# A change to a kernel

A Trainium2 kernel in Tile for eight cores. Each change is traced through the code before it is run; then its result is given, and at the end why.

## The inputs

From the reference program:

~~~python
D_MODEL = 1024
BATCH = 1
SEQ = 1024
DEPTH = 1
N_META = 16
EPS = 1e-6
D_FF = 2816
CHUNK = 64
A_DK = 128
A_DV = 128
A_HEADS = D_MODEL // A_DV
A_CONV = 4
A_WK = A_HEADS * A_DK
A_WV = A_HEADS * A_DV
B_N = 64
B_HEADS = D_MODEL // B_N
B_W = B_HEADS * B_N
W_LORA = 64
AA_LORA = 64
G_LORA = 160
B_GN_EPS = B_N * 1e-5
B_COLS = 3 * B_W + W_LORA + AA_LORA + G_LORA
IN_SIZES = (A_WK, A_WK, A_WV, A_WV, A_HEADS, A_HEADS, B_COLS, D_MODEL, D_MODEL)
IN_TOTAL = sum(IN_SIZES)
kernel_name = "meta_macaron_deltanet_rwkv7_hybrid"
~~~

The reference program's inputs, by name, type and shape, before any split over the cores:

~~~text
x: bfloat16 [1, 1024, 1024]
meta_tokens: bfloat16 [16, 1024]
ffn1_norm: bfloat16 [1, 1024]
ffn1_w_gu: bfloat16 [1, 1024, 5632]
ffn1_w_down: bfloat16 [1, 2816, 1024]
mix_norm: bfloat16 [1, 1024]
w_in: bfloat16 [1, 1024, 9520]
a_conv_w: bfloat16 [1, 4, 3072]
a_log_rate: bfloat16 [1, 8]
a_dt_bias: bfloat16 [1, 8]
a_out_norm: bfloat16 [1, 128]
b_shift_mu: bfloat16 [1, 3360]
b_w0: bfloat16 [1, 1024]
b_w_up: bfloat16 [1, 64, 1024]
b_a0: bfloat16 [1, 1024]
b_a_up: bfloat16 [1, 64, 1024]
b_g_up: bfloat16 [1, 160, 1024]
b_k_k: bfloat16 [1, 1024]
b_k_a: bfloat16 [1, 1024]
b_r_k: bfloat16 [1, 16, 64]
b_ln_gain: bfloat16 [1, 1024]
b_ln_bias: bfloat16 [1, 1024]
w_out: bfloat16 [1, 1024, 1024]
ffn2_norm: bfloat16 [1, 1024]
ffn2_w_gu: bfloat16 [1, 1024, 5632]
ffn2_w_down: bfloat16 [1, 2816, 1024]
final_norm: bfloat16 [1024]
~~~

## The kernel

This version passes the check below. Parts that the changes do not touch are left out, as marked.

~~~python
import math
from contextlib import ExitStack
import concourse.bass as bass
from concourse import mybir
from concourse.kernels.custom_comms import mesh
F = mybir.dt.float32
B = mybir.dt.bfloat16
A = mybir.AluOpType
AF = mybir.ActivationFunctionType
G8 = [list(range(8))]
ALL = ("core_a", "core_b", "hbm")
P = 128
S = 1152
NB = 9
GR = [(64, 384), (448, 384), (832, 320)]
NPRE = 3
C0 = -0.5 * math.exp(-0.5)
def input_shard_spec():
    s1 = (None, ALL)
    return {
        "x": (None, ALL, None),
        "meta_tokens": (ALL, None),
# ... lines 23 to 37 left out
def kernel(tc, ins, outs):
    nc = tc.nc
    V, ACT, PE, PL, SP = nc.vector, nc.scalar, nc.tensor, nc.gpsimd, nc.sync
    with ExitStack() as top:
# ... lines 42 to 45 left out
        cnt = [0]
        def ps(shape, dt=F, name=None):
            cnt[0] += 1
            return psp.tile(shape, dt, name=name or f"ps{cnt[0]}", tag="ps")
        def copy(i, out, in_):
            if i % 2 == 0:
                ACT.activation(out, in_, AF.Copy)
            else:
                V.tensor_copy(out, in_)
        pid = SP.partition_id()
        gpid = PL.partition_id()
        xt = cst.tile([P, 1024], B, name="xt")
        mt = cst.tile([2, 1024], B, name="mt")
        ACT.dma_start(out=xt[:], in_=ins["x"][0, :, :])
        ACT.dma_start(out=mt[:], in_=ins["meta_tokens"][:, :])
        prow = cst.tile([24, P], B, name="prow")
        rows = {}
        for i, nm in enumerate(("ffn1_norm", "mix_norm", "ffn2_norm")):
            ACT.dma_start(out=prow[8 * i : 8 * i + 8, :], in_=ins[nm][0, :].rearrange("(k p) -> k p", p=P))
            rows[nm] = 8 * i
        idb = cst.tile([P, P], B, name="idb")
        ones = cst.tile([P, P], B, name="ones")
        bones = cst.tile([P, P], B, name="bones")
        onf = cst.tile([1, 8], F, name="onf")
# ... lines 70 to 75 left out
        msk = cst.tile([P, 2, P], B, name="msk")
# ... lines 77 to 79 left out
        lvm = cst.tile([P, 6, P], B, name="lvm")
        for li in range(6):
# ... lines 82 to 87 left out
        rst = cst.tile([P, S], B, name="rst")
        V.memset(rst[:], 1.0)
        V.memset(rst[:].rearrange("p (c t) -> p c t", t=64)[:, :, 0:1], 0.0)
        NR = 30
        prow2 = cst.tile([NR, P], B, name="prow2")
        V.memset(prow2[:], 0.0)
        r0 = 0
        def prow_load(key, n, src, w=P):
            nonlocal r0
            PL.dma_start(out=prow2[r0 : r0 + n, 0:w], in_=src)
            rows[key] = r0
            r0 += n
# ... lines 100 to 105 left out
        for nm in ("b_w0", "b_a0", "b_k_k", "b_k_a", "b_ln_gain", "b_ln_bias"):
# ... lines 107 to 110 left out
        sc2 = cst.tile([P, 2], B, name="sc2")
        PL.dma_start(out=sc2[:, 0:1], in_=ins["a_log_rate"][0:1, 0:1].to_broadcast([P, 1]))
        PL.dma_start(out=sc2[:, 1:2], in_=ins["a_dt_bias"][0:1, 0:1].to_broadcast([P, 1]))
        fng = cst.tile([P, 1024], B, name="fng")
        selc = cst.tile([48, 2], B, name="selc")
        sel = cst.tile([48, 2, P], B, name="sel")
        with nc.allow_non_contiguous_dma(reason="one-hot columns"):
            for j in range(2):
                PL.dma_start(out=selc[:, j : j + 1], in_=idb[0:48, bass.ds(gpid + 32 + 8 * j, 1)])
        def col(key, j=0, n=P):
            if key in ("ffn1_norm", "mix_norm", "ffn2_norm"):
                return pcn[0:n, rows[key] + j : rows[key] + j + 1]
            return pc[0:n, rows[key] + j : rows[key] + j + 1]
        epsc = cst.tile([P, 4], F, name="epsc")
# ... lines 125 to 127 left out
        hT = cst.tile([P, 8, 130], F, name="hT")
        def norm_T(pool, src, gkey, n, out):
            sq = pool.tile([P, 8, n], B, name=f"sq{gkey}")
            ACT.activation(sq[:], src, AF.Square)
            pss = ps([P, n])
            for k in range(8):
                PE.matmul(pss[:], ones[:], sq[:, k, :], start=(k == 0), stop=(k == 7))
            rs = pool.tile([P, n], F, name=f"rs{gkey}")
            ACT.activation(rs[:], pss[:], AF.Abs_reciprocal_sqrt, bias=epsc[:, 0:1], scale=1.0 / 1024)
            for k in range(8):
                V.scalar_tensor_tensor(out[:, k, :], src[:, k, :], col(gkey, k), rs[:], A.mult, A.mult)
        def ffn_load(j, pool, wgu, which):
            t = pool.tile([P, 8, 512], B, name=f"{which}w{j}", tag=f"w{j}")
            for h in range(2):
                i = SP.dma_start(
                    out=t[:, :, 256 * h : 256 * h + 256],
                    in_=wgu[0, :, 2816 * h + 256 * j : 2816 * h + 256 * j + 256].rearrange("(k p) n -> p k n", p=P),
                )
                if gate_after:
                    nosync(i, gate_after[0], sync=True)
            return t
        def ffn_load_d(j, pool, wdn, which, tag):
            n = min(4, 22 - 4 * j)
            d = pool.tile([P, 4, 1024], B, name=f"{which}d{j}", tag=f"{tag}{j}")
            for h in range(0, n, 2):
                SP.dma_start(out=d[:, h : h + 2, :], in_=wdn[0, 512 * j + 128 * h : 512 * j + 128 * h + 256, :].rearrange("(k p) n -> p k n", p=P))
            return d
        gate_after = []
        def nosync(a, b, sync=False):
            tc.add_manual_dep(
                a.ins,
                b.ins.name,
                mybir.DependencyInfo(mybir.DependencyClass.Sync if sync else mybir.DependencyClass.NoSync, mybir.DependencyReason.DATA),
                reason="order",
            )
        def gate_up(pool, uT, n, wt, hm):
            for j in range(11):
# ... lines 165 to 172 left out
                sg = pool.tile([P, 2, n], B, name=f"sg{j}", tag="sg", bufs=2)
# ... lines 174 to 176 left out
        with tc.sbuf_pool(name="f1", bufs=1) as f1:
# ... lines 178 to 189 left out
            pcn = cst.tile([P, 24], F, name="pcn")
            V.tensor_copy(pcn[:], ptp[:])
            uT = f1.tile([P, 8, 130], B, name="uT1")
            norm_T(f1, hT[:], "ffn1_norm", 130, uT)
            hm = f1.tile([P, 22, 130], B, name="hm1")
# ... lines 195 to 209 left out
            u2 = cst.tile([P, 8, 130], B, name="u2")
            norm_T(f1, hT[:], "mix_norm", 130, u2)
            ev = rp.tile([P, 8, 8, 130], B, name="ev")
            evl = rp.tile([P, 8, 3, 130], B, name="evl")
            mesh.tile_mesh_allgather_device(tc, ev[:], u2[:], "R p k t -> S p R k t", replica_groups=G8)
            lo = cst.tile([P, 3, 130], B, name="lo")
# ... lines 216 to 224 left out
            with tc.issue_after(mlo.ins), tc.issue_after(clo.ins), tc.issue_after(qlo.ins):
                selcf = cst.tile([48, 2], F, name="selcf")
# ... lines 227 to 231 left out
                pc = cst.tile([P, NR], F, name="pc")
                V.tensor_copy(pc[:], ptp[:])
                sc2f = cst.tile([P, 2], F, name="sc2f")
                V.tensor_copy(sc2f[:], sc2[:])
                nrate = cst.tile([P, 1], F, name="nrate")
# ... lines 237 to 239 left out
                hw0 = cst.tile([P, 6], F, name="hw0")
# ... lines 241 to 244 left out
        merged = cst.tile([P, 1024], B, name="merged")
        mall = cst.tile([P, 8, P], B, name="mall")
        def open_right():
            rgt.close()
            p = top.enter_context(tc.sbuf_pool(name="rq", bufs=1, side="right", reuse_waits="tile"))
            wo = p.tile([P, 8, 1024], B, name="wo")
            i = SP.dma_start(out=wo[:], in_=ins["w_out"][0, :, :].rearrange("(k p) n -> p k n", p=P))
            nosync(i, gate_after[0], sync=True)
            return p, wo, [ffn_load(j, p, ins["ffn2_w_gu"], "f2") for j in range(NPRE)]
# ... lines 254 to 257 left out
        with tc.sbuf_pool(name="f2", bufs=1, reuse_waits="tile") as f2:
# ... lines 259 to 268 left out
            u3 = f2.tile([P, 8, P], B, name="u3")
            h2 = hT[:, :, 0:128]
            norm_T(f2, h2, "ffn2_norm", 128, u3)
            idf = f2.tile([P, P], F, name="idf")
            V.tensor_copy(idf[:], idb[:])
            htok = f2.tile([P, 1024], F, name="htok")
# ... lines 275 to 279 left out
            hm = f2.tile([P, 22, P], B, name="hm2")
# ... lines 281 to 285 left out
            ss = f2.tile([P, 2], F, name="ss")
            junk = f2.tile([P, 1024], B, name="junk")
# ... lines 288 to 291 left out
            st = f2.tile([P, 1], F, name="st")
            V.tensor_tensor(st[:], ss[:, 0:1], ss[:, 1:2], A.add)
            rs = f2.tile([P, 1], F, name="rsf")
            ACT.activation(rs[:], st[:], AF.Abs_reciprocal_sqrt, bias=epsc[:, 0:1], scale=1.0 / 1024)
            fin = f2.tile([P, 1024], B, name="fin")
            V.scalar_tensor_tensor(fin[:], htok[:], rs[:], fng[:], A.mult, A.mult)
            for h in range(2):
                fall = f2.tile([P, 8, 512], B, name=f"fall{h}", tag=f"w{5 + h}")
                mesh.tile_mesh_allgather_device(tc, fall[:], fin[:, 512 * h : 512 * h + 512], "R p f -> S p R f", replica_groups=G8)
                (SP if h else ACT).dma_start(
                    out=outs[0][0, :, 512 * h : 512 * h + 512].rearrange("(r p) f -> p r f", p=P), in_=fall[:]
                )
class Sched:
    def __init__(self, banks=8):
        self.free = banks
        self.ev = set()
    def rel(self, n=1):
        self.free += n
    def done(self, *names):
        self.ev.update(names)
    def run(self, tasks):
        live = [[t, 0] for t in tasks]
        while live:
            moved = False
            for e in list(live):
                r = e[1]
                if isinstance(r, tuple):
                    if not all(x in self.ev for x in r):
                        continue
                elif r > self.free:
                    continue
                else:
                    self.free -= r
                moved = True
                try:
                    e[1] = next(e[0])
                except StopIteration:
                    live.remove(e)
            assert moved, [(t[0].__name__, t[1], self.free) for t in live]
def mix(tc, nc, ins, mx, ps, copy, g):
    V, ACT, PE, PL, SP = nc.vector, nc.scalar, nc.tensor, nc.gpsimd, nc.sync
    idb, ones, bones, msk, lvm, rst, sel, onf = (g[k] for k in ("idb", "ones", "bones", "msk", "lvm", "rst", "sel", "onf"))
    col, hw0, epsc, nrate, dtb = (g[k] for k in ("col", "hw0", "epsc", "nrate", "dtb"))
    merged, win, lup, ev, evl, nosync = (g[k] for k in ("merged", "win", "lup", "ev", "evl", "nosync"))
    eps6, eq6, epsg = epsc[:, 0:1], epsc[:, 1:2], epsc[:, 2:3]
    NBUF_B, NBUF_F = 34, 12
    sc = Sched()
    rel, done = sc.rel, sc.done
    T = K()
    def tb(name, shape=None):
        return mx.tile(shape or [P, S], B, name=name, tag="b", bufs=NBUF_B)
    def tf(name, shape=None, dt=F):
        return mx.tile(shape or [P, S], dt, name=name, tag="f", bufs=NBUF_F)
    def blk(t, b):
        return t[:, 128 * b : 128 * b + 128]
    def d3(t):
        return t[:].rearrange("p (b t) -> p b t", t=P)
    R64 = slice(64, S)
    X_ = slice(128, S)
    cc = [0]
    def evac(out, in_):
        cc[0] += 1
        copy(cc[0], out, in_)
    phases = {"p": [], "s": [], "r": [], "e": [], "q": []}
    before = {"s": "p", "r": "s", "e": "r", "q": "e"}
    def act(ph, *a, **kw):
        i = ACT.activation(*a, **kw)
        if ph in before:
            for o in phases[before[ph]]:
                nosync(i, o)
            later = list(phases)[list(phases).index(ph) + 1 :]
            assert not any(phases[x] for x in later), (ph, later)
        phases[ph].append(i)
        return i
    def zero64(t, n=P):
        PL.memset(t[0:n, 0:64], 0.0)
    def bcast(m, n, k=NB):
        return m.unsqueeze(1).to_broadcast([P, n, P])
    def chunked(t, cols=R64):
        return t[:, cols].rearrange("p (c t) -> p c t", t=64)
    def proj(m0, mn, put):
        for i in range(3):
            yield 1
            p = ps([P, 384], name=f"pj{m0}_{i}")
            for k in range(8):
                lt = win[:, k, m0 : m0 + mn]
                if i < 2:
                    mm = PE.matmul(p[0:mn, :], lt, ev[:, 3 * i : 3 * i + 3, k, 0:128], start=(k == 0), stop=(k == 7))
                else:
                    PE.matmul(p[0:mn, 0:256], lt, ev[:, 6:8, k, 0:128], start=(k == 0), stop=(k == 7), skip_group_check=True)
                    PE.matmul(p[0:mn, 256:272], lt, ev[:, 0:8, k, 128:130], start=False, stop=(k == 7), skip_group_check=True)
            if not g["gate_after"]:
                g["gate_after"].append(mm)
            yield 0
            if i < 2:
                put(p[0:mn, :], slice(128 + 384 * i, 512 + 384 * i))
            else:
                put(p[0:mn, 0:256], slice(896, 1152))
                put(p[0:mn, 256:272], slice(112, 128))
            rel()
    def raw(name, m0):
        t = tb(name)
        PL.memset(t[:, 0:112], 0.0)
        def put(src, cols):
            evac(t[:, cols], src)
        yield from proj(m0, P, put)
        return t
    def diag(name, c, n=P):
        d = mx.tile([P, P], B, name=name, tag="dg", bufs=8)
        V.tensor_scalar(d[0:n, 0:n], idb[0:n, 0:n], c, None, A.mult)
        return d
    def rwkv_proj(nm, m, j):
        rw = yield from raw("raw_" + nm, 128 * m)
        d = tb("d_" + nm)
        PL.tensor_tensor(d[:, R64], rw[:, 63 : S - 1], rw[:, R64], A.subtract)
        t = tb("s_" + nm)
        zero64(t)
        V.scalar_tensor_tensor(t[:, R64], d[:, R64], col(f"mu{j}"), rw[:, R64], A.mult, A.add)
        setattr(T, "s_" + nm, t)
        done("s_" + nm)
    def conv(nm, j, rw):
        t = tb("s_" + nm)
        zero64(t)
        dgs = [diag(f"cw{nm}_{i}", col(f"cw{j}", i)) for i in range(4)]
        for c0, cn in GR:
            yield 1
            p = ps([P, 384])
            for i in range(4):
                PE.matmul(p[:, 0:cn], dgs[i][:], rw[:, c0 - 3 + i : c0 - 3 + i + cn], start=(i == 0), stop=(i == 3))
            yield 0
            act("s", t[:, c0 : c0 + cn], p[:, 0:cn], AF.Silu)
            rel()
        setattr(T, "s_" + nm, t)
        done("s_" + nm)
    def conv_task(nm, j):
        yield ("raw_" + nm,)
        yield from conv(nm, j, getattr(T, "raw_" + nm))
    def proj_stream():
        for nm, m in (("ak", 1), ("aq", 0), ("av", 2)):
            setattr(T, "raw_" + nm, (yield from raw("raw_" + nm, 128 * m)))
            done("raw_" + nm)
        for nm, m, j in (("bk", 5, 1), ("r", 4, 0), ("bv", 6, 2)):
            yield from rwkv_proj(nm, m, j)
        for nm, m in (("z", 3), ("ga", 7), ("gb", 8)):
            t = tb("raw_" + nm)
            def put(src, cols, t=t):
                if cols.start >= 128:
                    evac(t[:, cols], src)
            yield from proj(128 * m, P, put)
            setattr(T, "raw_" + nm, t)
        T.ret = g["open_right"]()
        done("gates_raw")
    def raw_lo(name, j, mn=P):
        t = tb(name)
        V.memset(t[0:mn, 0:112], 0.0)
        V.tensor_copy(t[0:mn, X_].rearrange("p (r t) -> p r t", t=P), evl[0:mn, :, j, 0:128])
        V.tensor_copy(t[0:mn, 112:128].rearrange("p (r t) -> p r t", t=2), evl[0:mn, :, j, 128:130])
        return t
    def shift(rw, key, j, dst, n=P):
        d1 = diag(f"dm{key}{j}", col(key, j, n), n)
        d2 = mx.tile([P, P], B, name=f"dn{key}{j}", tag="dg", bufs=8)
        V.tensor_scalar(d2[0:n, 0:n], d1[0:n, 0:n], -1.0, None, A.mult)
        for c0, cn in GR:
            yield 1
            p = ps([P, 384])
            PE.matmul(p[0:n, 0:cn], idb[0:n, 0:n], rw[0:n, c0 : c0 + cn], start=True, stop=False)
            PE.matmul(p[0:n, 0:cn], d2[0:n, 0:n], rw[0:n, c0 : c0 + cn], start=False, stop=False)
            PE.matmul(p[0:n, 0:cn], d1[0:n, 0:n], rw[0:n, c0 - 1 : c0 - 1 + cn], start=False, stop=True)
            yield 0
            dst(p[:, 0:cn], slice(c0, c0 + cn))
            rel()
    def lora():
        raw_lA = raw_lo("raw_lA", 0)
        raw_g1 = raw_lo("raw_g1", 2, 48)
        raw_g0 = raw_lo("raw_g0", 1)
        beta = tb("beta")
        rl = tf("rl")
        for c0, cn in GR:
            cs = slice(c0, c0 + cn)
            yield 2
            p = ps([P, 384])
            PE.matmul(p[:, 0:cn], sel[:, 0, :], raw_g1[0:48, cs], start=True, stop=True)
            p2 = ps([P, 384])
            PE.matmul(p2[:, 0:cn], sel[:, 1, :], raw_g1[0:48, cs], start=True, stop=True)
            yield 0
            act("s", beta[:, cs], p[:, 0:cn], AF.Tanh, scale=0.5)
            act("p", rl[:, cs], p2[:, 0:cn], AF.Softplus, bias=dtb)
            rel(2)
        V.tensor_scalar(beta[:, R64], beta[:, R64], 0.5, 0.5, A.mult, A.add)
        T.beta, T.rl = beta, rl
        lA = tb("lA")
        def put_lA(p, cs):
            act("s", lA[0:64, cs], p[0:64, :], AF.Tanh)
            V.tensor_copy(lA[64:128, cs], p[64:128, :])
        yield from shift(raw_lA, "mu3", 0, put_lA)
        tw = tf("tw")
        ta = tb("ta")
        for c0, cn in GR:
            cs = slice(c0, c0 + cn)
            yield 2
            p = ps([P, 384])
            PE.matmul(p[:, 0:cn], lup[0:64, 0, :], lA[0:64, cs], start=True, stop=True)
            p2 = ps([P, 384])
            PE.matmul(p2[:, 0:cn], lup[64:128, 0, :], lA[64:128, cs], start=True, stop=True)
            yield 0
            act("s", tw[:, cs], p[:, 0:cn], AF.Tanh, bias=hw0[:, 0:1], scale=0.5)
            act("s", ta[:, cs], p2[:, 0:cn], AF.Tanh, bias=hw0[:, 1:2], scale=0.5)
            rel(2)
        T.tw, T.ta = tw, ta
        done("lora")
        sg0 = tb("sg0")
        yield from shift(raw_g0, "mu3", 1, lambda p, cs: act("s", sg0[:, cs], p, AF.Tanh, scale=0.5))
        sg1 = tb("sg1")
        PL.memset(sg1[:], 0.0)
        yield from shift(raw_g1, "mu5", 0, lambda p, cs: act("s", sg1[0:32, cs], p[0:32, :], AF.Tanh, scale=0.5), 32)
        V.tensor_scalar(sg0[:, R64], sg0[:, R64], 0.5, 0.5, A.mult, A.add)
        V.tensor_scalar(sg1[0:32, R64], sg1[0:32, R64], 0.5, 0.5, A.mult, A.add)
        gate = tb("gate")
        for c0, cn in GR:
            cs = slice(c0, c0 + cn)
            yield 1
            p = ps([P, 384])
            PE.matmul(p[:, 0:cn], lup[:, 1, :], sg0[:, cs], start=True, stop=False)
            PE.matmul(p[:, 0:cn], lup[:, 2, :], sg1[:, cs], start=False, stop=True)
            yield 0
            evac(gate[:, cs], p[:, 0:cn])
            rel()
        T.gate = gate
        done("gate")
    def inv_norm(src, om, eps_col, scale, cols, name, ph="r"):
        sq = tb(name + "_sq")
        ACT.activation(sq[:, cols], src[:, cols], AF.Square)
        out = tb(name + "_r")
        grs = GR if cols.start == 64 else [(128, 512), (640, 512)]
        for c0, cn in grs:
            yield 1
            p = ps([P, 512])
            PE.matmul(p[:, 0:cn], om, sq[:, c0 : c0 + cn], start=True, stop=True)
            yield 0
            act(ph, out[:, c0 : c0 + cn], p[:, 0:cn], AF.Abs_reciprocal_sqrt, bias=eps_col, scale=scale)
            rel()
        return out
    def tail_exp(cum, name, scale):
        d = tf(name + "_d")
        V.tensor_tensor(chunked(d), chunked(cum)[:, :, 63:64].to_broadcast([P, 17, 64]), chunked(cum), A.subtract)
        e = tb(name + "_e")
        act("e", e[:, R64], d[:, R64], AF.Exp, scale=scale)
        return e
    def prod(name, a, b, eng=None):
        t = tb(name)
        zero64(t)
        (eng or V).tensor_tensor(t[:, R64], a[:, R64], b[:, R64], A.mult)
        return t
    G3 = ((0, 3), (3, 3), (6, 3))
    G5 = ((0, 5), (5, 4))
    def transp(src, name):
        t = tb(name, [P, NB, P])
        for b0, bn in G5:
            yield 1
            p = ps([P, 8, P], B)
            for i in range(bn):
                PE.transpose(p[:, i, :], src(b0 + i), idb[:])
            yield 0
            V.tensor_copy(t[:, b0 : b0 + bn, :], p[:, 0:bn, :])
            rel()
        return t
    S_ALL = ("gate", "s_ak", "s_aq", "s_av")
    nr = []
    def norm_done(x):
        nr.append(x)
        done(x)
        if len(nr) == 3:
            done("R")
    def kk_norm():
        yield S_ALL + ("s_bk",)
        kk = tb("kk")
        zero64(kk)
        V.tensor_scalar(kk[:, R64], T.s_bk[:, R64], col("b_k_k"), None, A.mult)
        kr = yield from inv_norm(kk, bones[:], eps6, 1.0, R64, "kk")
        V.tensor_tensor(kk[:, R64], kk[:, R64], kr[:, R64], A.mult)
        T.kk = kk
        norm_done("kk")
    def dk_norm():
        yield S_ALL
        kr = yield from inv_norm(T.s_ak, ones[:], eps6, 1.0, R64, "dk")
        T.kh = prod("kh", T.s_ak, kr)
        T.kb = prod("kb", T.kh, T.beta)
        norm_done("dk")
    def dq_norm():
        yield S_ALL
        qr = yield from inv_norm(T.s_aq, ones[:], eq6, 128.0, R64, "dq")
        T.qh = prod("qh", T.s_aq, qr)
        norm_done("dq")
    def rwkv_ops():
# ... lines 586 to 588 left out
        H = tf("H")
# ... lines 590 to 597 left out
        rL = mx.tile([P, 18], F, name="rL")
        act("e", rL[:, 1:18], chunked(H)[:, :, 63], AF.Exp, scale=C0)
        T.rL = rL
# ... lines 601 to 609 left out
        AR = tf("AR", [P, NB, 2, P], B)
# ... lines 611 to 621 left out
        T.AR, T.Bt = AR, Bt
        done("AR")
        Kt = prod("Kt", k2, rN)
        T.Kt = Kt
# ... lines 626 to 629 left out
        T.Bht = yield from transp(lambda b: blk(Bh, b), "Bht")
        T.Kht = yield from transp(lambda b: blk(Kh, b), "Kht")
# ... lines 632 to 634 left out
        T.rkb = rkb
        yield ("s_bv",)
        T.Vt = yield from transp(lambda b: blk(T.s_bv, b), "Vt")
        RH = tf("RH", [P, NB, 2, P], B)
        for b0, bn in G5:
# ... lines 640 to 646 left out
        T.RH = RH
        yield ("MK",)
        for b0, bn in G3:
# ... lines 650 to 658 left out
    T.NR, T.MK = {}, {}
    def rwkv_mats(h, kind):
        yield ("AR", "Kt")
        hp = slice(64 * h, 64 * h + 64)
        dst = tf(f"{kind}{h}", [P, NB, 2, P], B)
        lt = T.Bt if kind == "NR" else T.Kt
        for b0 in range(0, NB, 2):
            bn = min(2, NB - b0)
            yield 1
            p = ps([P, 2, 2, P])
            for i in range(bn):
                PE.matmul(p[:, i, :, :], blk(lt[hp, :], b0 + i), T.AR[hp, b0 + i, :, :], start=True, stop=True)
            yield 0
            V.tensor_tensor(dst[:, b0 : b0 + bn, :, :], p[:, 0:bn, :, :], msk[:].unsqueeze(1).to_broadcast([P, bn, 2, P]), A.mult)
            rel()
        (T.NR if kind == "NR" else T.MK)[h] = dst
        done(f"{kind}{h}")
        if kind == "MK" and len(T.MK) == 2:
            done("MK")
    def delta_ops():
        yield ("lora",)
        rl = T.rl
# ... lines 681 to 690 left out
        ccol = mx.tile([P, 16], F, name="ccol")
# ... lines 692 to 708 left out
        eL = mx.tile([P, 18], F, name="eL")
        act("e", eL[:, 1:18], chunked(Cc)[:, :, 63], AF.Exp, scale=nrate[:])
        T.eL = eL
        NT = tb("dNT", [P, NB, P])
        for b0, bn in G3:
            yield 1
            p = ps([P, 4, P])
            for i in range(bn):
                PE.matmul(p[:, i, :], blk(kh, b0 + i), blk(kb, b0 + i), start=True, stop=True)
            yield 0
            V.tensor_tensor(NT[:, b0 : b0 + bn, :], p[:, 0:bn, :], d3(Ds)[:, b0 : b0 + bn, :], A.mult)
            rel()
        T.NTd = NT
        done("NTd")
        aT = tb("daT", [P, NB, P])
        for b0, bn in G3:
            yield 1
            p = ps([P, 4, P])
# ... lines 727 to 729 left out
            V.tensor_tensor(aT[:, b0 : b0 + bn, :], p[:, 0:bn, :], d3(Di)[:, b0 : b0 + bn, :], A.mult)
            rel()
        T.aT = aT
        vb = prod("vb", T.s_av, T.beta)
        kbg = prod("kbg", kb, eG)
        ktl = prod("ktl", kh, eT)
        T.qg = prod("qg", qh, eG, PL)
        T.vbt = yield from transp(lambda b: blk(vb, b), "vbt")
        T.kbt = yield from transp(lambda b: blk(kbg, b), "kbt")
        T.ktt = yield from transp(lambda b: blk(ktl, b), "ktt")
        done("dops")
    T.XT = {}
    def inv_prep(h, nt):
        yield ((f"NR{h}",) if h < 2 else ("NTd",))
        NT = nt()
        XT = tb(f"T{h}_0", [P, NB, P])
        V.tensor_tensor(XT[:], NT, bcast(lvm[:, 0, :], NB), A.mult)
        V.tensor_tensor(XT[:], XT[:], bcast(idb[:], NB), A.add)
        T.XT[h, 0] = XT
        T.XT[h, 0, "X"] = tb(f"X{h}_0", [P, NB, P])
        done(f"inv{h}")
        for li in range(1, 6):
            CT = tb(f"C{h}_{li}", [P, NB, P])
            (V if (li == 1 or h == 2) else PL).tensor_tensor(CT[:], NT, bcast(lvm[:, li, :], NB), A.mult)
            T.XT[h, li] = tb(f"T{h}_{li}", [P, NB, P])
            T.XT[h, li, "Y"] = tb(f"Y{h}_{li}", [P, NB, P])
            T.XT[h, li, "C"] = CT
            if li < 5:
                T.XT[h, li, "X"] = tb(f"X{h}_{li}", [P, NB, P])
            done(f"inv{h}_{li}")
            yield (f"inv{h}_{li - 1}_a",) if li > 1 else 0
    cnt = {}
    def inv_task(h, b0, bn):
        bs = slice(b0, b0 + bn)
        yield (f"inv{h}",)
        def back(li):
            XT, X = T.XT[h, li], T.XT[h, li, "X"]
            yield 1
            p = ps([P, 8, P], B)
            for i in range(bn):
                PE.transpose(p[:, i, :], XT[:, b0 + i, :], idb[:])
            yield 0
            copy(li, X[:, bs, :], p[:, 0:bn, :])
            rel()
        yield from back(0)
        for li in range(1, 6):
            yield (f"inv{h}_{li}",)
            CT, Y, X, XT, XT2 = T.XT[h, li, "C"], T.XT[h, li, "Y"], T.XT[h, li - 1, "X"], T.XT[h, li - 1], T.XT[h, li]
            yield 1
            p = ps([P, 4, P])
            for i in range(bn):
                PE.matmul(p[:, i, :], CT[:, b0 + i, :], X[:, b0 + i, :], start=True, stop=True)
            yield 0
            copy(0, Y[:, bs, :], p[:, 0:bn, :])
            rel()
            yield 1
            p = ps([P, 4, P])
            for i in range(bn):
                PE.matmul(p[:, i, :], Y[:, b0 + i, :], XT[:, b0 + i, :], start=True, stop=True)
            yield 0
            V.tensor_tensor(XT2[:, bs, :], p[:, 0:bn, :], XT[:, bs, :], A.add)
            rel()
            if li < 5:
                yield from back(li)
            key = f"inv{h}_{li}_a"
            cnt[key] = cnt.get(key, 0) + 1
            done(key) if li < 5 else None
            if cnt[key] == 3:
                done(f"TT{h}") if li == 5 else None
    def gates():
        yield ("gates_raw", "R")
        zt = tb("zt")
        act("e", zt[:, X_], T.raw_z[:, X_], AF.Tanh, scale=0.5)
        act("e", T.raw_ga[:, X_], T.raw_ga[:, X_], AF.Tanh, scale=0.5)
        act("e", T.raw_gb[:, X_], T.raw_gb[:, X_], AF.Tanh, scale=0.5)
        yield 0
        PL.tensor_scalar(zt[:, X_], zt[:, X_], 0.5, 0.5, A.mult, A.add)
        PL.tensor_tensor(T.raw_z[:, X_], T.raw_z[:, X_], zt[:, X_], A.mult)
        PL.tensor_scalar(T.raw_ga[:, X_], T.raw_ga[:, X_], 0.5, 0.5, A.mult, A.add)
        PL.tensor_tensor(T.raw_z[:, X_], T.raw_z[:, X_], T.raw_ga[:, X_], A.mult)
        PL.tensor_scalar(T.raw_gb[:, X_], T.raw_gb[:, X_], 0.5, 0.5, A.mult, A.add)
        PL.tensor_tensor(T.raw_gb[:, X_], T.raw_gb[:, X_], T.gate[:, X_], A.mult)
        done("gates")
    def rwkv_post():
        UW = tf("UW", [P, NB, 2, P], B)
        yield ("TT0", "TT1", "RH")
        for b0 in range(0, NB, 2):
            bn = min(2, NB - b0)
            yield 1
            p = ps([P, 2, 2, P])
            for i in range(bn):
                for h in range(2):
                    PE.matmul(p[:, i, h, :], T.XT[h, 5][:, b0 + i, :], T.RH[:, b0 + i, h, :], start=True, stop=True)
            yield 0
            copy(0, UW[:, b0 : b0 + bn, :, :], p[:, 0:bn, :, :])
            rel()
        T.UW = UW
        done("UW")
        T.rPT = tf("rPT", [P, 18, P], B)
        T.rQ = tf("rQ", [P, 18, P], B)
        PL.memset(T.rPT[:], 0.0)
        PL.memset(T.rQ[:], 0.0)
        for c in range(1, 17):
            b, hf = c // 2, c % 2
            tp = slice(64 * hf, 64 * hf + 64)
            yield 1
            pP = ps([P, 2, 64])
            for h in range(2):
                hp = slice(64 * h, 64 * h + 64)
                if c > 1:
                    PE.matmul(pP[hp, 0, :], UW[tp, b, h, 64:128], T.Bht[tp, b, hp], start=True, stop=True)
                PE.matmul(pP[hp, 1, :], T.Bht[tp, b, hp], UW[tp, b, h, 0:64], start=True, stop=False, skip_group_check=True)
                PE.matmul(pP[hp, 1, :], T.Kht[tp, b, hp], T.Vt[tp, b, hp], start=False, stop=True, skip_group_check=True)
            yield 0
            for h in range(2):
                hp = slice(64 * h, 64 * h + 64)
                if c > 1:
                    V.scalar_tensor_tensor(T.rPT[hp, c, hp], idb[hp, hp], T.rL[hp, c : c + 1], pP[hp, 0, :], A.mult, A.add)
                ACT.activation(T.rQ[hp, c, hp], pP[hp, 1, :], AF.Copy)
            rel()
            done(f"rPQ{c}")
    def chain(tag):
        yield (tag + "PQ1",)
        Xs = tf(tag + "Xs", [P, 18, P], B)
        PT, Q = getattr(T, tag + "PT"), getattr(T, tag + "Q")
        setattr(T, tag + "X", Xs)
        V.tensor_copy(Xs[:, 2, :], Q[:, 1, :])
        done(f"{tag}X2")
        for c in range(2, 17):
            yield (f"{tag}PQ{c}",)
            yield 1
            p = ps([P, P])
            PE.matmul(p[:], PT[:, c, :], Xs[:, c, :], start=True, stop=True)
            yield 0
            V.tensor_tensor(Xs[:, c + 1, :], p[:], Q[:, c, :], A.add)
            rel()
            done(f"{tag}X{c + 1}")
    def rwkv_out():
        yield ("UW",)
        RW = tb("RW")
        for q in range(2):
            yield 1
            p = ps([P, 4, P])
            for i in range(4):
                b = 1 + 4 * q + i
                for h in range(2):
                    PE.matmul(p[64 * h : 64 * h + 64, i, :], T.UW[:, b, h, 64:128], T.NR[h][:, b, 1, :], start=True, stop=True)
            yield 0
            V.tensor_tensor(d3(RW)[:, 1 + 4 * q : 5 + 4 * q, :], p[:], T.AR[:, 1 + 4 * q : 5 + 4 * q, 1, :], A.add)
            rel()
        y = tb("y")
        for b in range(1, 9):
            yield (f"rX{2 * b + 1}",)
            yield 1
            p = ps([P, P])
            for i in range(2):
                c = 2 * b + i
                PE.matmul(p[:, 64 * i : 64 * i + 64], T.rX[:, c, :], RW[:, 64 * c : 64 * c + 64], start=(i == 0), stop=False, skip_group_check=True)
            for h in range(2):
                hp = slice(64 * h, 64 * h + 64)
                PE.matmul(p[hp, :], T.UW[:, b, h, 0:64], T.NR[h][:, b, 1, :], start=False, stop=False, skip_group_check=True)
                PE.matmul(p[hp, :], T.Vt[:, b, hp], T.MK[h][:, b, 1, :], start=False, stop=True, skip_group_check=True)
            yield 0
            copy(0, blk(y, b), p[:])
            rel()
        yc = tb("yc")
        bon = tb("bon")
        for c0, cn in ((128, 512), (640, 512)):
            cs = slice(c0, c0 + cn)
            yield 2
            p = ps([P, 512])
            PE.matmul(p[:], bones[:], y[:, cs], start=True, stop=True)
            p2 = ps([P, 512])
            PE.matmul(p2[:], bones[:], T.rkb[:, cs], start=True, stop=True)
            yield 0
            V.scalar_tensor_tensor(yc[:, cs], p[:], -1.0 / 64, y[:, cs], A.mult, A.add)
            V.tensor_tensor(bon[:, cs], p2[:], T.s_bv[:, cs], A.mult)
            rel(2)
        yield ("dops", "gates", "AR")
        yr = yield from inv_norm(yc, bones[:], epsg, 1.0 / 64, X_, "y", "q")
        V.tensor_tensor(yc[:, X_], yc[:, X_], yr[:, X_], A.mult)
        V.tensor_scalar(yc[:, X_], yc[:, X_], col("b_ln_gain"), col("b_ln_bias"), A.mult, A.add)
        V.tensor_tensor(yc[:, X_], yc[:, X_], bon[:, X_], A.add)
        yield ("gates",)
        V.tensor_tensor(yc[:, X_], yc[:, X_], T.raw_gb[:, X_], A.mult)
        T.yo = yc
        done("yo")
    def delta_post():
        yield ("TT2", "dops")
        U = tb("dU", [P, NB, P])
        W = tb("dW", [P, NB, P])
        TT = T.XT[2, 5]
        for b0, bn in G3:
            for rhs, dst in ((T.vbt, U), (T.kbt, W)):
                yield 1
                p = ps([P, 4, P])
                for i in range(bn):
                    PE.matmul(p[:, i, :], TT[:, b0 + i, :], rhs[:, b0 + i, :], start=True, stop=True)
                yield 0
                evac(dst[:, b0 : b0 + bn, :], p[:, 0:bn, :])
                rel()
        T.U, T.W = U, W
        done("dUW")
        T.dPT = tf("dPT", [P, 18, P], B)
        T.dQ = tf("dQ", [P, 18, P], B)
        for c in range(1, 17):
            b, hf = c // 2, c % 2
            tp = slice(64 * hf, 64 * hf + 64)
            yield 1
            pP = ps([P, 2, P])
            if c > 1:
                PE.matmul(pP[:, 0, :], W[tp, b, :], T.ktt[tp, b, :], start=True, stop=True)
            PE.matmul(pP[:, 1, :], T.ktt[tp, b, :], U[tp, b, :], start=True, stop=True)
            yield 0
            if c > 1:
                V.scalar_tensor_tensor(T.dPT[:, c, :], idb[:], T.eL[:, c : c + 1], pP[:, 0, :], A.mult, A.subtract)
            ACT.activation(T.dQ[:, c, :], pP[:, 1, :], AF.Copy)
            rel()
            done(f"dPQ{c}")
    def delta_out():
        yield ("dUW",)
        QW = tb("QW")
        for q in range(2):
            yield 1
            p = ps([P, 4, P])
            for i in range(4):
                b = 1 + 4 * q + i
                PE.matmul(p[:, i, :], T.W[:, b, :], T.aT[:, b, :], start=True, stop=True)
            yield 0
            V.tensor_tensor(d3(QW)[:, 1 + 4 * q : 5 + 4 * q, :], d3(T.qg)[:, 1 + 4 * q : 5 + 4 * q, :], p[:], A.subtract)
            rel()
        o = tb("o")
        for b in range(1, 9):
            yield (f"dX{2 * b + 1}",)
            yield 1
            p = ps([P, P])
            for i in range(2):
                c = 2 * b + i
                PE.matmul(p[:, 64 * i : 64 * i + 64], T.dX[:, c, :], QW[:, 64 * c : 64 * c + 64], start=(i == 0), stop=False, skip_group_check=True)
            PE.matmul(p[:], T.U[:, b, :], T.aT[:, b, :], start=False, stop=True, skip_group_check=True)
            yield 0
            copy(0, blk(o, b), p[:])
            rel()
        yield ("dops", "gates", "AR")
        orr = yield from inv_norm(o, ones[:], eps6, 1.0 / 128, X_, "o", "q")
        V.tensor_tensor(o[:, X_], o[:, X_], orr[:, X_], A.mult)
        yield ("gates",)
        V.scalar_tensor_tensor(o[:, X_], o[:, X_], col("a_out_norm"), T.raw_z[:, X_], A.mult, A.mult)
        yield ("yo",)
        V.tensor_tensor(merged[:], o[:, X_], T.yo[:, X_], A.add)
    sc.run(
        [chain("r"), chain("d"), lora(), conv_task("ak", 1), conv_task("aq", 0), conv_task("av", 2), proj_stream(), rwkv_ops(), delta_ops()]
        + [kk_norm(), dk_norm(), dq_norm()]
        + [inv_prep(2, lambda: T.NTd[:]), inv_prep(0, lambda: T.NR[0][:, :, 0, :]), inv_prep(1, lambda: T.NR[1][:, :, 0, :])]
        + [inv_task(h, b0, bn) for b0, bn in G3 for h in (2, 0, 1)]
        + [rwkv_mats(0, "NR"), rwkv_mats(1, "NR"), rwkv_mats(0, "MK"), rwkv_mats(1, "MK"), gates()]
        + [rwkv_post(), delta_post(), rwkv_out(), delta_out()]
    )
    return T.ret
def load_win(nc, ins, rp, pid):
    win = rp.tile([P, 8, 1456], B, name="win")
    w = ins["w_in"]
    offs = [0, 1024, 2048, 3072, 4112, 5136, 6160, 7472, 8496]
    order = [5, 4, 6, 1, 0, 2, 3, 7, 8]
    def wload(dst, n, off):
        nc.sync.dma_start(out=win[:, :, dst : dst + n], in_=w[0, :, off].rearrange("(k p) n -> p k n", p=P))
    wload(1152, 288, slice(7184, 7472))
    wload(1440, 16, slice(4096, 4112))
    for m in order:
        wload(128 * m, 128, bass.ds(pid * 128 + offs[m], 128))
    lup = rp.tile([P, 3, P], B, name="lup")
    nc.vector.memset(lup[:], 0.0)
    nc.sync.dma_start(out=lup[0:64, 0, :], in_=ins["b_w_up"][0, :, :])
    nc.sync.dma_start(out=lup[64:128, 0, :], in_=ins["b_a_up"][0, :, :])
    nc.sync.dma_start(out=lup[:, 1, :], in_=ins["b_g_up"][0, 0:128, :])
    nc.sync.dma_start(out=lup[0:32, 2, :], in_=ins["b_g_up"][0, 128:160, :])
    return win, lup
~~~

## The check

Each version is built for the chip and then run in the instruction-level simulator with its race detector on. The run must end, and the outputs must be finite and agree with the reference within bounds. A version can fail by a data race, a semaphore race, a deadlock, NaN or inf, wrong values, a read of memory that it has not written, or a refusal by the build. The simulator fills memory that was never written with NaN and refuses most reads of bytes that still belong to an earlier tile. Tile gives a tile its slot at its first write; tiles of one tag take their slots in the order in which the code first writes them, while other ready work may be reordered; a deadlock over slots is found when the kernel is built.

## Change 1, to the kernel above

~~~diff
--- before.py
+++ after.py
@@ -312,22 +312,20 @@
     def run(self, tasks):
         live = [[t, 0] for t in tasks]
         while live:
-            moved = False
-            for e in list(live):
+            for e in live:
                 r = e[1]
                 if isinstance(r, tuple):
-                    if not all(x in self.ev for x in r):
-                        continue
-                elif r > self.free:
-                    continue
-                else:
+                    if all(x in self.ev for x in r):
+                        break
+                elif r <= self.free:
                     self.free -= r
-                moved = True
-                try:
-                    e[1] = next(e[0])
-                except StopIteration:
-                    live.remove(e)
-            assert moved, [(t[0].__name__, t[1], self.free) for t in live]
+                    break
+            else:
+                raise AssertionError([(t[0].__name__, t[1], self.free) for t in live])
+            try:
+                e[1] = next(e[0])
+            except StopIteration:
+                live.remove(e)
 def mix(tc, nc, ins, mx, ps, copy, g):
     V, ACT, PE, PL, SP = nc.vector, nc.scalar, nc.tensor, nc.gpsimd, nc.sync
     idb, ones, bones, msk, lvm, rst, sel, onf = (g[k] for k in ("idb", "ones", "bones", "msk", "lvm", "rst", "sel", "onf"))
@@ -359,8 +357,8 @@
         if ph in before:
             for o in phases[before[ph]]:
                 nosync(i, o)
-            later = list(phases)[list(phases).index(ph) + 1 :]
-            assert not any(phases[x] for x in later), (ph, later)
+        later = list(phases)[list(phases).index(ph) + 1 :]
+        assert not any(phases[x] for x in later), (ph, later)
         phases[ph].append(i)
         return i
     def zero64(t, n=P):
@@ -403,7 +401,7 @@
     def rwkv_proj(nm, m, j):
         rw = yield from raw("raw_" + nm, 128 * m)
         d = tb("d_" + nm)
-        PL.tensor_tensor(d[:, R64], rw[:, 63 : S - 1], rw[:, R64], A.subtract)
+        (V if nm == "bk" else PL).tensor_tensor(d[:, R64], rw[:, 63 : S - 1], rw[:, R64], A.subtract)
         t = tb("s_" + nm)
         zero64(t)
         V.scalar_tensor_tensor(t[:, R64], d[:, R64], col(f"mu{j}"), rw[:, R64], A.mult, A.add)
@@ -413,25 +411,37 @@
         t = tb("s_" + nm)
         zero64(t)
         dgs = [diag(f"cw{nm}_{i}", col(f"cw{j}", i)) for i in range(4)]
+        if nm == "av":
+            for d in dgs:
+                V.tensor_scalar(d[:], d[:], 0.5, None, A.mult)
+            yield ("R",)
         for c0, cn in GR:
             yield 1
             p = ps([P, 384])
             for i in range(4):
                 PE.matmul(p[:, 0:cn], dgs[i][:], rw[:, c0 - 3 + i : c0 - 3 + i + cn], start=(i == 0), stop=(i == 3))
             yield 0
-            act("s", t[:, c0 : c0 + cn], p[:, 0:cn], AF.Silu)
+            if nm == "av":
+                act("e", t[:, c0 : c0 + cn], p[:, 0:cn], AF.Tanh)
+                V.scalar_tensor_tensor(t[:, c0 : c0 + cn], t[:, c0 : c0 + cn], 1.0, p[:, 0:cn], A.add, A.mult)
+            else:
+                act("s", t[:, c0 : c0 + cn], p[:, 0:cn], AF.Silu)
             rel()
         setattr(T, "s_" + nm, t)
         done("s_" + nm)
     def conv_task(nm, j):
         yield ("raw_" + nm,)
         yield from conv(nm, j, getattr(T, "raw_" + nm))
+    def proj_a(nm, m):
+        setattr(T, "raw_" + nm, (yield from raw("raw_" + nm, 128 * m)))
+        done("raw_" + nm)
     def proj_stream():
-        for nm, m in (("ak", 1), ("aq", 0), ("av", 2)):
-            setattr(T, "raw_" + nm, (yield from raw("raw_" + nm, 128 * m)))
-            done("raw_" + nm)
-        for nm, m, j in (("bk", 5, 1), ("r", 4, 0), ("bv", 6, 2)):
-            yield from rwkv_proj(nm, m, j)
+        yield from proj_a("ak", 1)
+        yield from rwkv_proj("bk", 5, 1)
+        yield from proj_a("aq", 0)
+        yield from rwkv_proj("r", 4, 0)
+        yield from proj_a("av", 2)
+        yield from rwkv_proj("bv", 6, 2)
         for nm, m in (("z", 3), ("ga", 7), ("gb", 8)):
             t = tb("raw_" + nm)
             def put(src, cols, t=t):
@@ -466,17 +476,18 @@
         raw_g0 = raw_lo("raw_g0", 1)
         beta = tb("beta")
         rl = tf("rl")
-        for c0, cn in GR:
-            cs = slice(c0, c0 + cn)
-            yield 2
-            p = ps([P, 384])
-            PE.matmul(p[:, 0:cn], sel[:, 0, :], raw_g1[0:48, cs], start=True, stop=True)
-            p2 = ps([P, 384])
-            PE.matmul(p2[:, 0:cn], sel[:, 1, :], raw_g1[0:48, cs], start=True, stop=True)
-            yield 0
-            act("s", beta[:, cs], p[:, 0:cn], AF.Tanh, scale=0.5)
-            act("p", rl[:, cs], p2[:, 0:cn], AF.Softplus, bias=dtb)
-            rel(2)
+        for j in (1, 0):
+            for c0, cn in GR:
+                cs = slice(c0, c0 + cn)
+                yield 1
+                p = ps([P, 384])
+                PE.matmul(p[:, 0:cn], sel[:, j, :], raw_g1[0:48, cs], start=True, stop=True)
+                yield 0
+                if j:
+                    act("p", rl[:, cs], p[:, 0:cn], AF.Softplus, bias=dtb)
+                else:
+                    act("s", beta[:, cs], p[:, 0:cn], AF.Tanh, scale=0.5)
+                rel()
         V.tensor_scalar(beta[:, R64], beta[:, R64], 0.5, 0.5, A.mult, A.add)
         T.beta, T.rl = beta, rl
         lA = tb("lA")
@@ -499,11 +510,15 @@
             rel(2)
         T.tw, T.ta = tw, ta
         done("lora")
+        T.raw_g0, T.raw_g1 = raw_g0, raw_g1
+    def glora():
+        yield ("R",)
+        raw_g0, raw_g1 = T.raw_g0, T.raw_g1
         sg0 = tb("sg0")
-        yield from shift(raw_g0, "mu3", 1, lambda p, cs: act("s", sg0[:, cs], p, AF.Tanh, scale=0.5))
+        yield from shift(raw_g0, "mu3", 1, lambda p, cs: act("e", sg0[:, cs], p, AF.Tanh, scale=0.5))
         sg1 = tb("sg1")
         PL.memset(sg1[:], 0.0)
-        yield from shift(raw_g1, "mu5", 0, lambda p, cs: act("s", sg1[0:32, cs], p[0:32, :], AF.Tanh, scale=0.5), 32)
+        yield from shift(raw_g1, "mu5", 0, lambda p, cs: act("e", sg1[0:32, cs], p[0:32, :], AF.Tanh, scale=0.5), 32)
         V.tensor_scalar(sg0[:, R64], sg0[:, R64], 0.5, 0.5, A.mult, A.add)
         V.tensor_scalar(sg1[0:32, R64], sg1[0:32, R64], 0.5, 0.5, A.mult, A.add)
         gate = tb("gate")
@@ -555,7 +570,7 @@
             V.tensor_copy(t[:, b0 : b0 + bn, :], p[:, 0:bn, :])
             rel()
         return t
-    S_ALL = ("gate", "s_ak", "s_aq", "s_av")
+    S_ALL = ("lora", "s_ak", "s_aq")
     nr = []
     def norm_done(x):
         nr.append(x)
@@ -730,6 +745,7 @@
             V.tensor_tensor(aT[:, b0 : b0 + bn, :], p[:, 0:bn, :], d3(Di)[:, b0 : b0 + bn, :], A.mult)
             rel()
         T.aT = aT
+        yield ("s_av",)
         vb = prod("vb", T.s_av, T.beta)
         kbg = prod("kbg", kb, eG)
         ktl = prod("ktl", kh, eT)
@@ -797,7 +813,7 @@
             if cnt[key] == 3:
                 done(f"TT{h}") if li == 5 else None
     def gates():
-        yield ("gates_raw", "R")
+        yield ("gates_raw", "R", "gate")
         zt = tb("zt")
         act("e", zt[:, X_], T.raw_z[:, X_], AF.Tanh, scale=0.5)
         act("e", T.raw_ga[:, X_], T.raw_ga[:, X_], AF.Tanh, scale=0.5)
@@ -905,7 +921,7 @@
             V.scalar_tensor_tensor(yc[:, cs], p[:], -1.0 / 64, y[:, cs], A.mult, A.add)
             V.tensor_tensor(bon[:, cs], p2[:], T.s_bv[:, cs], A.mult)
             rel(2)
-        yield ("dops", "gates", "AR")
+        yield ("dops", "gates", "AR", "s_av")
         yr = yield from inv_norm(yc, bones[:], epsg, 1.0 / 64, X_, "y", "q")
         V.tensor_tensor(yc[:, X_], yc[:, X_], yr[:, X_], A.mult)
         V.tensor_scalar(yc[:, X_], yc[:, X_], col("b_ln_gain"), col("b_ln_bias"), A.mult, A.add)
@@ -970,7 +986,7 @@
             yield 0
             copy(0, blk(o, b), p[:])
             rel()
-        yield ("dops", "gates", "AR")
+        yield ("dops", "gates", "AR", "s_av")
         orr = yield from inv_norm(o, ones[:], eps6, 1.0 / 128, X_, "o", "q")
         V.tensor_tensor(o[:, X_], o[:, X_], orr[:, X_], A.mult)
         yield ("gates",)
@@ -978,12 +994,11 @@
         yield ("yo",)
         V.tensor_tensor(merged[:], o[:, X_], T.yo[:, X_], A.add)
     sc.run(
-        [chain("r"), chain("d"), lora(), conv_task("ak", 1), conv_task("aq", 0), conv_task("av", 2), proj_stream(), rwkv_ops(), delta_ops()]
-        + [kk_norm(), dk_norm(), dq_norm()]
-        + [inv_prep(2, lambda: T.NTd[:]), inv_prep(0, lambda: T.NR[0][:, :, 0, :]), inv_prep(1, lambda: T.NR[1][:, :, 0, :])]
-        + [inv_task(h, b0, bn) for b0, bn in G3 for h in (2, 0, 1)]
-        + [rwkv_mats(0, "NR"), rwkv_mats(1, "NR"), rwkv_mats(0, "MK"), rwkv_mats(1, "MK"), gates()]
-        + [rwkv_post(), delta_post(), rwkv_out(), delta_out()]
+        [lora(), conv_task("ak", 1), kk_norm(), dk_norm(), conv_task("aq", 0), dq_norm()]
+        + [chain("r"), chain("d"), rwkv_ops(), delta_ops(), conv_task("av", 2), rwkv_mats(0, "NR"), rwkv_mats(1, "NR")]
+        + [inv_prep(0, lambda: T.NR[0][:, :, 0, :]), inv_prep(1, lambda: T.NR[1][:, :, 0, :]), inv_prep(2, lambda: T.NTd[:])]
+        + [inv_task(h, b0, bn) for b0, bn in G3 for h in (0, 1, 2)]
+        + [rwkv_mats(0, "MK"), rwkv_mats(1, "MK"), rwkv_post(), delta_post(), rwkv_out(), delta_out(), glora(), gates(), proj_stream()]
     )
     return T.ret
 def load_win(nc, ins, rp, pid):
~~~

### Trace

**Step 1. The hunks, in order.**
- `Sched.run`: the round-robin pass over `live` becomes "advance the first runnable task, then restart from the front". The list order is now a strict priority. It decides the code order of every tile.
- `act`: the phase assertion now also covers phase "p".
- `rwkv_proj`: the "bk" subtraction moves from `PL` to `V`.
- `conv`: for "av", the diagonals are halved, a wait on "R" is added, and Silu becomes Tanh plus `scalar_tensor_tensor` in phase "e".
- `proj_stream`: new order ak, bk, aq, r, av, bv.
- `lora`: two single-bank loops, j=1 (Softplus) then j=0 (Tanh). The gate part becomes `glora`, after "R", in phase "e".
- `S_ALL` is now ("lora", "s_ak", "s_aq"). Waits on "s_av" and "gate" are added in `delta_ops`, `gates`, `rwkv_out` and `delta_out`.
- `sc.run`: new task order. Tags touched: "b" (34), "f" (12), "dg" (8), "ps".

**Step 2. Do the phase assertions hold?** `lora` is first in the list and never finds fewer than one or two free banks, so it runs to its end alone: three "p", then "s" only. Then `proj_stream`, last in the list, advances only when all others are blocked. After `raw_ak` comes conv ak ("s"). `raw_bk` and `s_bk` follow, then `raw_aq` and conv aq ("s"). Only now do "lora", "s_ak" and "s_aq" all hold, so `kk_norm`, `dk_norm` and `dq_norm` issue "r", and the third sets "R". The printed later "e" uses (`glora`, conv av, `gates`) wait on "R". The "q" uses wait on "dops", "gates", "AR" and "s_av", and "gates" now waits on "gate". Some waits of `rwkv_ops` and `delta_ops` are left out, so their own "e" positions are not judged. The printed order satisfies the assertion.

**Step 3. Is the new Silu right, and legal?** With halved weights p = x/2, so `(tanh(p) + 1) * p` is x·sigmoid(x). The halving is exact in bf16 short of underflow. The `V` instruction reads `t` from SBUF and `p` from PSUM, one PSUM tensor input, which the Trainium skill's PSUM page allows. `t` is written by the `ACT` line just above, and Tile orders the pair. The skill's ScalarE page lists tanh in the `exp_and_others` set, so phase "e" can hold both.

**Step 4. Who writes the moved reads?** `T.raw_g0` and `T.raw_g1` are set at the end of `lora`, before "R". `T.beta` is set before "lora", which `dk_norm` awaits. `vb` reads `T.s_av` after `yield ("s_av",)`. `T.gate` is read in `gates` after "gate". The `V` subtraction for bk reads columns 63 onward of `rw`, covered by the memset of 0:112 and by the three puts. These close.

**Step 5. Bank counting in lora.** Each loop does `yield 1`, one `ps`, `rel()`, which balances. `proj` still has one acquire and one `rel` per group, so `self.free` returns to 8.

**Step 6. What order do the inverse tasks take under strict priority?** `rwkv_mats(0,"NR")` and `rwkv_mats(1,"NR")` stand before `inv_prep(0)` and `inv_prep(1)`, and both wait on the same events. Both therefore finish before any inverse work of heads 0 and 1.

`inv_prep(0)` writes T0_0 and C0_1, passes `yield 0` and writes C0_2; it stops on "inv0_1_a". `inv_prep(1)` does the same.

The tasks then stand as (0, b0=0), (1, 0), (2, 0), (0, 3), (1, 3), and so on.

First trip: task (0,0) runs `back(0)`, then li=1. Its `done(key)` sits outside the count of three (`done(key) if li < 5`), so "inv0_1_a" is set by block 0 alone. `inv_prep(0)`, higher in the list, then writes C0_3.

Middle trip: at li=3 task (0,0) finds "inv0_3" set and eight banks free, so it never blocks.

Last trip: li=5 writes Y0_5 and T0_5, and the task ends. Task (1,0) follows and does the same for head 1. Only after (1,0), and (2,0) if runnable, can (0,3) start.

**Step 7. How many "b" slots does that hold?** Per head the tag-"b" tiles are T0..T5 (6), X0..X4 (5), C1..C5 (5) and Y1..Y5 (5): 21. Each is a full `[P, NB, P]` tile, and blocks b0=3 and b0=6 still access every one: `CT[:, b0 + i, :]`, `X[:, b0 + i, :]`, `Y[:, bs, :]`, `XT2[:, bs, :]`. None can be released before tasks (0,3) and (0,6) have issued.

When (1,0) ends, code order has asked for 21 + 21 = 42 live slots, against `NBUF_B` = 34. Other tiles live at that moment come on top: `Kt`, read by the MK tasks further down the list, then `qh` and `beta`. The left-out lines can only raise the count.

**Step 8. Can reordering rescue it?** Blocks (0,3) and (0,6) first-write no new "b" tile, so they might run ahead while head 1 waits for a slot. But each of their operations first writes a PSUM tile, and all of these share tag "ps", whose tiles are first written in code order. The "ps" tiles of (1,0) come earlier.

Suppose a first write of (1,0) has no slot:
- If it is Y, the next "ps" tile is the matmul reading that Y.
- If it is T, the next is the transpose in `back` reading XT, or the li=5 end.
- If it is X, the next is `CT` times that X.
- If it is C, the next reads that C.

In every case the following "ps" first write depends on the stalled tile. All later "ps" first writes queue behind it, (0,3) and (0,6) included. Those are exactly the accesses that would free head 0's slots. The cycle is: slot of (1,0), release of head 0's tiles, "ps" tiles of (0,3), "ps" tile of (1,0), slot of (1,0).

The stall must come before (1,0) ends, since head 0's 21 tiles stay held and at most 13 slots remain for the 21 of head 1. It cannot land only on T1_5, the last of them, where (1,0) has no further "ps" tile.

**Step 9. Did the earlier scheduler avoid it?** It advanced every runnable task once per pass, so the three blocks of a head moved level by level. Old levels' C, X, Y and T were finished within a few passes, and the code stayed under 34. The removed pass structure was what bounded the live tiles.

**Step 10. Remaining places.** "dg": `lora` takes 2, ak 4, aq 4, `glora` 4, av 4. `raw_av` comes after "R" is set, so the av diagonals do not wait on a later "dg" tile. The "f" tag's late tiles do not pile up in the same way, and it matters less than the "b" cycle.

**Step 11. Forecast.** The values, phases and names check out as far as the printed lines go. The one certain fault is the slot cycle on tag "b" through tag "ps", which depends only on printed lines and on no timing. The build should report it as a deadlock before any simulation.

Verdict before the run: it deadlocks (chance of passing: 5 in 100).

### Result

The version deadlocked.

~~~text
concourse.bass_interp.DeadlockException: Deadlock detected!
Tile X2_4_1450 (needed by I-1484, InstActivation from kernel.py::52) is waiting for a slot of tag 'b' of pool 'mx' (bufs=34); all of that tag's slots are held by Bt_1344, C2_1_1396, C2_2_1401, C2_3_1426, C2_4_1446, C2_5_1466, T2_0_1392, T2_1_1398, T2_2_1403, T2_3_1428, T2_4_1448, X2_0_1395, X2_1_1400, X2_2_1405, X2_3_1430, Y2_1_1399, Y2_2_1404, Y2_3_1429, Y2_4_1449, beta_991, bn__1334, dT_e_1356, daT_1376, eG_1352, k2_1331, kb_1303, kh_1300, qh_1318, rG_1321, rN_1322, rT_e_1327, raw_g0_987, raw_g1_983, raw_r_1242.
If the tiles on a line above must be live at the same time, raise bufs= for their tag or give some of them another tag.
Core 0, ins I-1486, InstMatmult from kernel.py::797 deadlocked waiting for instruction I-1484, InstActivation from kernel.py::52 to complete in instruction I-1486
Core 0, ins I-1487, InstMatmult from kernel.py::797 deadlocked waiting for instruction I-1484, InstActivation from kernel.py::52 to complete in instruction I-1487
Core 0, ins I-1487, InstMatmult from kernel.py::797 deadlocked waiting for instruction I-1486, InstMatmult from kernel.py::797 to start in instruction I-1487
Core 0, ins I-1488, InstMatmult from kernel.py::797 deadlocked waiting for instruction I-1486, InstMatmult from kernel.py::797 to start in instruction I-1488
Core 0, ins I-1489, InstActivation from kernel.py::52 deadlocked waiting for instruction I-1487, InstMatmult from kernel.py::797 to complete in instruction I-1489
Core 0, ins I-1489, InstActivation from kernel.py::52 deadlocked waiting for instruction I-1486, InstMatmult from kernel.py::797 to complete in instruction I-1489
Core 0, ins I-1489, InstActivation from kernel.py::52 deadlocked waiting for instruction I-1484, I
~~~

## Trying a fix

Steps 6 to 8 name the right kind of cycle, but it closes inside head 2. `X2_4` finds all 34 "b" slots held: 18 by head 2 (C 5, T 5, X 4, Y 4) and 16 by others, such as `beta`, `kb` and `raw_r`. The new `Sched.run` lets task (2, 0) pass every level before (2, 3) starts, since its lone `done(key)` opens the next one. The held tiles still need (2, 3) and (2, 6), whose "ps" tiles come later. The repair tried here closes each level over three blocks. Counting three alone still leaves two levels open: about 10 tiles each for heads 0 and 1, beside about 15 others. So `inv_prep` must also await its own level, which keeps the priority list and `NBUF_B`.

~~~diff
--- before.py
+++ after.py
@@ -774,5 +774,5 @@
                 T.XT[h, li, "X"] = tb(f"X{h}_{li}", [P, NB, P])
             done(f"inv{h}_{li}")
-            yield (f"inv{h}_{li - 1}_a",) if li > 1 else 0
+            yield (f"inv{h}_{li}_a",)
     cnt = {}
     def inv_task(h, b0, bn):
@@ -810,6 +810,6 @@
             key = f"inv{h}_{li}_a"
             cnt[key] = cnt.get(key, 0) + 1
-            done(key) if li < 5 else None
             if cnt[key] == 3:
+                done(key)
                 done(f"TT{h}") if li == 5 else None
     def gates():
~~~

Each head now holds at most six "b" tiles at a level: C, Y, two X and two T. Head 2 then needs about 23 slots with its neighbours and `dNT`, and heads 0 and 1 together about 27, under 34. `inv_prep` also ends, because level 5 now sets its key. The "f" count appears to stay at or under 12. Left-out lines of `rwkv_ops` and `delta_ops` could still hide a second fault, but a pass is likely. Chance of passing: 84 in 100.

The patched version passed the check.

The run confirms that the patched version builds and passes, though it was not run on a chip. It cures the fault, and gives up blocks running levels ahead and C written a level early. The added own-level wait was not tested alone. "opens the next one" is inexact: before the patch, level li's key opened level li + 2. The "about 15 others" and the "f" count partly rest on guesses at left-out lines.

## Why change 1 failed

A tile that spans all nine blocks keeps its slot until every block's accesses are past, so the number of levels that one block may run ahead has to fit `NBUF_B` beside the other live tiles. Tile gives slots at first writes, in code order within a tag. The full pass over `live` protected these lines: it advanced the three blocks of a head level by level.

On a chip. The build stops while the instructions are being ordered, so no program exists and nothing reaches a chip.

The trace in hindsight. Steps 6 to 8 decided it: block 0 runs through while its siblings pin whole tiles, and "ps" order blocks the rescue.

The instance was wrong. Step 7's "21 + 21 = 42 live slots" was not reached, as head 2 alone filled the tag with its neighbours. Step 8's "The stall must come before (1,0) ends, since head 0's 21 tiles stay held" is false: the stall is in (2,0), with no tile of head 0 or 1 among the holders.

Step 8's "If it is C, the next reads that C" is false: in the failing version `inv_prep` writes the C of levels 1 and 2 before `back(0)`, whose transpose reads T0, and each later C one level ahead, so there the next "ps" tile of the block belongs to a matmul that reads the previous C. A later one of the same block reads the stalled C, and the cycle closes there all the same.

Step 9's "stayed under 34" was not counted. Step 6 did not consider that `proj_stream`, last in the list, had opened `raw_r` but not finished it, while `NTd` was ready. NR0 and NR1 were likely still waiting for it, through left-out lines of `rwkv_ops`.

To carry over. When a task scheduler changes from round-robin to strict priority, count the slots that one block's run-through holds while sibling blocks still have to access the same whole-width tiles, for each task that can become runnable first, including those whose rivals wait on the lowest-priority task.
